# A change to a kernel

A Trainium2 kernel in raw Bass. Each change is traced through the code before it is run; then its result is given, and at the end why.

## The inputs

From the reference program:

~~~python
D_MODEL = 1024
BATCH = 1
SEQ = 512
DEPTH = 2
N_EVEN = (DEPTH + 1) // 2
N_ODD = DEPTH // 2
EPS = 1e-6
D_FF = 2816
N_MEM = 256
XA_HEADS = 4
XA_HEAD_DIM = D_MODEL // XA_HEADS
A_HEADS = 8
A_HEAD_DIM = 64
A_WIDTH = A_HEADS * A_HEAD_DIM
KV_RANK = 256
IDX_HEADS = 8
IDX_DIM = 64
TOPK_MAX = 256
Q_BLOCK = 128
B_WIDTH = D_MODEL - A_WIDTH
B_BLOCKS = 8
B_BLOCK_DIM = B_WIDTH // B_BLOCKS
CONV_W = 4
LRU_C = 8.0
EVEN_SPLITS = (A_WIDTH, KV_RANK, IDX_HEADS * IDX_DIM, IDX_DIM, IDX_HEADS, B_WIDTH, B_WIDTH)
EVEN_IN = sum(EVEN_SPLITS)
GLA_HEADS = 4
GLA_DK = D_MODEL // 2
GLA_DV = D_MODEL
GLA_DKH = GLA_DK // GLA_HEADS
GLA_DVH = GLA_DV // GLA_HEADS
GLA_GATE_RANK = 16
GLA_TAU = 16.0
GLA_CHUNK = 64
ODD_SPLITS = (GLA_DK, GLA_DK, GLA_DV, GLA_GATE_RANK, GLA_DV)
ODD_IN = sum(ODD_SPLITS)
N_FFN1_PRE, N_FFN1_POST, N_MIX_PRE, N_MIX_POST, N_XA_PRE, N_XA_POST, N_MEM_NORM, N_FFN2_PRE, N_FFN2_POST = range(9)
N_NORMS = 9
~~~

The reference program's inputs, by name, type and shape:

~~~text
x: float32 [1, 512, 1024]
mem: float32 [1, 256, 1024]
norms: float32 [2, 9, 1024]
ffn_w_gu: float32 [2, 2, 1024, 5632]
ffn_w_down: float32 [2, 2, 2816, 1024]
xa_w_q: float32 [2, 1024, 1024]
xa_w_kv: float32 [2, 1024, 2048]
xa_w_o: float32 [2, 1024, 1024]
ev_w_in: float32 [1, 1024, 2376]
ev_kv_norm: float32 [1, 256]
ev_w_uk: float32 [1, 256, 512]
ev_w_uv: float32 [1, 256, 512]
ev_conv_w: float32 [1, 4, 512]
ev_conv_b: float32 [1, 512]
ev_w_ra: float32 [1, 8, 64, 64]
ev_b_ra: float32 [1, 8, 64]
ev_w_ri: float32 [1, 8, 64, 64]
ev_b_ri: float32 [1, 8, 64]
ev_lam: float32 [1, 512]
ev_w_out: float32 [1, 1024, 1024]
od_w_in: float32 [1, 1024, 3088]
od_w_g2: float32 [1, 16, 512]
od_b_g: float32 [1, 512]
od_head_norm: float32 [1, 256]
od_w_out: float32 [1, 1024, 1024]
~~~

## The kernel

This version passes the check below. Parts that the changes do not touch are left out, as marked.

~~~python
import math
import numpy as np
import concourse.bass as bass
from concourse import mybir
from contextlib import ExitStack
DM, SEQ, NMEM = 1024, 512, 256
DFF = 2816
P = 128
KT = DM // P
TT = SEQ // P
FT = DFF // P
MT = NMEM // P
EPS = 1e-6
UB = 8
UW = UB * P
# ... lines 16 to 28 left out
PLAIN = 2
SEVEN = FT - PLAIN
# ... lines 31 to 43 left out
UNITS = {
    "ffn": [("gate_up", 2 * FT), ("down", len(DOWN))],
# ... lines 46 to 64 left out
def trunk(nc, parts, x, mem, wstream, cols, gains, post_gains, mem_gains, head_gain, w_ra, w_ri, w_g2, out):
    f32, f32r = mybir.dt.float32, mybir.dt.float32r
    ALU, ACT, AX = mybir.AluOpType, mybir.ActivationFunctionType, mybir.AxisListType
    U, NU = unit_starts(parts)
    NP = len(parts)
    ctx = ExitStack()
    with ctx:
# ... lines 72 to 89 left out
        with ExitStack() as early:
            early.enter_context(nc.sbuf_tensor("x_upper", [P, KT, SEQ], f32r))
            w_late_x = early.enter_context(nc.sbuf_tensor("w_late_x", [P, 2, UW], f32r))
        x_both = sb("x_both", [P, 2, KT, SEQ], f32r)
        x_hi, x_lo = x_both[:, 0, :, :], x_both[:, 1, :, :]
        w_raw = sb("w_raw", [P, 2, UW])
        w_hi = sb("w_hi", [P, SLOTS, UW], f32r)
        w_lo = sb("w_lo", [P, SLOTS, UW], f32r)
# ... lines 98 to 106 left out
        with ExitStack() as own:
# ... lines 108 to 112 left out
            w_raw_odd = part_sb("w_raw_odd", [P, 2, UW])
        with ExitStack() as own:
            w_late = [own.enter_context(nc.sbuf_tensor(f"w_late{n}", [P, 2, UW], f32r)) for n in range(LATE)]
        with ExitStack() as own:
# ... lines 117 to 122 left out
            w_late_c = [part_sb("w_late_c0", [P, 2, UW], f32r)]
# ... lines 124 to 136 left out
            w_late_c += [part_sb(f"w_late_c{n}", [P, 2, UW], f32r) for n in range(1, LATE)]
# ... lines 138 to 192 left out
        w_hi_ready = sem("w_hi_ready")
        w_ready = sem("w_ready")
# ... lines 195 to 284 left out
        for i, (kind, _, _) in enumerate(parts):
            for seg, k in UNITS[kind]:
                for q in range(k):
                    u = U[i, seg] + q
                    KIND.append(kind)
                    if seg == "gate_up" and q >= 2 * PLAIN:
# ... lines 291 to 309 left out
        for i, (kind, _, _) in enumerate(parts):
            for seg, k in UNITS[kind]:
                for q in range(k):
# ... lines 313 to 317 left out
                    if seg == "gate_up" and q >= 2 * PLAIN:
# ... lines 319 to 378 left out
        def split_hi(act, v):
# ... lines 380 to 382 left out
            nc.scalar.activation(weights(v)[0], raw(v), ACT.Copy).then_inc(w_hi_ready, 1)
        def split_lo(dve, v):
            dve.wait_ge(w_hi_ready, v + 1)
            wh, wl = weights(v)
            nc.vector.tensor_tensor(wl, raw(v), wh.bitcast(f32), ALU.subtract).then_inc(w_ready, 1)
# ... lines 388 to 397 left out
        def half_slots(i, first, n):
            s, c = (SLOT[U[i, "gate_up"]] + first // 2) % SLOTS, first % 2 * SEQ
            return w_hi[:, s, c:c + n * SEQ], w_lo[:, s, c:c + n * SEQ]
        def pair_raw(par):
            return (w_raw if par == 0 else w_raw_odd)[:, :, :].rearrange("p a b -> p (a b)")
        def sums(par):
            return f[:, 2 * par:2 * par + 2, :].rearrange("p a b -> p (a b)")
        def pair_count(it, par, per, base):
            return it * (2 * per) + (per * par + base)
# ... lines 407 to 415 left out
        def pair_in(i, it, par, n):
            u = U[i, "gate_up"] + 2 * PLAIN + 2 * par + n
            return it * 16 + (RAW_COUNT[u] - PLAIN // 2) * 16
# ... lines 419 to 425 left out
        SEVENS = [nffn[i] * SEVEN - PLAIN for i in range(NP)]
# ... lines 427 to 430 left out
        def unit_tile(pe, v, like, dst, xh, xl):
            pe.wait_ge(w_ready, v + 1)
# ... lines 433 to 512 left out
        def _(sp):
# ... lines 514 to 521 left out
            for i, (kind, _, _) in enumerate(parts):
                for seg, k in UNITS[kind]:
                    for u in range(max(2, U[i, seg]), U[i, seg] + k):
                        if seg == "down":
                            at = DOWN[u - U[i, seg]]
                            if at == ("block", 1, 0):
                                sp.wait_ge(w_free, U[i, "gate_up"] + 2 * PLAIN + 2)
# ... lines 529 to 531 left out
                            elif at == ("row", 1, BT):
                                sp.wait_ge(w_free, U[i, seg] - 2 + 3)
                                for k in range(BU):
                                    if k == 1:
                                        sp.wait_ge(prod, 5 * (SEVENS[i] + FT))
                                    sp.dma_start(AT22[k], block_rows(i, FT // 2 + BU + k)).then_inc(block_in[1], 16)
                            elif at == ("row", 0, BT):
                                sp.wait_ge(w_ready, U[i, seg] + DOWN.index(("block", 7, BU - 1)) + 1)
# ... lines 540 to 543 left out
                        if RAW[u] >= 2 and u < U[i, seg] + 2 * PLAIN + 4:
                            sp.wait_ge(w_free, U[i, seg] + 3)
                        else:
                            sp.wait_ge(w_ready, RAW_BEFORE[u] + 1)
# ... lines 548 to 557 left out
        def _(pool):
# ... lines 559 to 565 left out
            def even(i):
                count = [0]
                def link(ins):
                    count[0] += 1
                    ins.then_inc(e["pool_link"], 1)
                    pool.wait_ge(e["pool_link"], count[0])
                nc.gpsimd.memset(e_bd[:, :, :, :], 0.0).then_inc(e["bd0"], 1)
                nc.gpsimd.memset(e_xb[:, :, 0:CONV - 1], 0.0).then_inc(e["pad"], 1)
                link(nc.gpsimd.memset(e_tri[:, :], 0.0))
                nc.gpsimd.affine_select(out=e_tri[:, :], in_=e_tri[:, :], compare_op=ALU.is_ge, fill=MASKED, base=0,
                                        pattern=[[-1, P]], channel_multiplier=1).then_inc(e["tri"], 1)
                def fill(b):
                    pool.wait_ge(e["acc"], IH * b)
                    diag = e_sc[:, b - 1, b * P:(b + 1) * P]
                    nc.gpsimd.affine_select(out=diag, in_=diag, compare_op=ALU.is_ge, fill=NOT_CAUSAL, base=0,
                                            pattern=[[-1, P]], channel_multiplier=1).then_inc(e["filled"], 1)
                def conv(c):
                    pool.wait_ge(p_free, PT0[i, "x_b"] + c + 3)
                    w0 = COLS["conv_w"] + c * CONV
                    b0 = COLS["conv_b"] + c
                    for k in range(CONV):
                        if k == 0:
                            link(nc.gpsimd.tensor_scalar(e_xc[:, c, :], e_xb[:, c, 0:SEQ], col[:, w0:w0 + 1],
                                                         col[:, b0:b0 + 1], ALU.mult, ALU.add))
                        else:
                            link(nc.gpsimd.tensor_tensor(tmp[:, 3, :], e_xb[:, c, k:k + SEQ],
                                                         col[:, w0 + k:w0 + k + 1].to_broadcast([P, SEQ]), ALU.mult))
                            ins = nc.gpsimd.tensor_tensor(e_xc[:, c, :], e_xc[:, c, :], tmp[:, 3, :], ALU.add)
                            if k < CONV - 1:
                                link(ins)
                            else:
                                ins.then_inc(e["conv"], 1)
                fill(1)
                conv(0)
                conv(1)
                fill(2)
                conv(2)
                conv(3)
                def lower(v):
                    pool.wait_ge(w_hi_ready, v + 1)
                    pool.wait_ge(w_ready, v)
                    wh, wl = weights(v)
                    nc.gpsimd.tensor_tensor(wl, raw(v), wh.bitcast(f32), ALU.subtract).then_inc(w_ready, 1)
                for v in range(U[i, "x_b"] + 3 + AHEAD, U[i, "q"] + 1 + AHEAD):
                    lower(v)
                    if v == U[i, "x_b"] + 3 + AHEAD:
                        fill(3)
                for c in range(LRUT):
                    T, R, Z = f_r[:, c, :], tmp[:, c, :], e_t[:, c % 2, :]
                    pool.wait_ge(e["sig"], LRUT + c + 1)
                    nc.gpsimd.tensor_tensor(e_xc[:, c, :], e_xc[:, c, :], f_i[:, c, :], ALU.mult).then_inc(e["t2"], 1)
                    pool.wait_ge(e["tanh"], c + 1)
                    link(nc.gpsimd.tensor_scalar(R, R, 0.5, 0.5, ALU.mult, ALU.add))
                    link(nc.gpsimd.tensor_tensor(Z, T, R, ALU.mult))
                    link(nc.gpsimd.tensor_tensor(Z, Z, R, ALU.add))
                    link(nc.gpsimd.tensor_scalar(Z, Z, -1.0, 2.0, ALU.mult, ALU.add))
                    link(nc.gpsimd.tensor_tensor(R, R, Z, ALU.mult))
                    pool.wait_ge(e["t2"], c + 1)
                    nc.gpsimd.tensor_scalar(f_i[:, c, :], R, 2.0, -1.0, ALU.mult, ALU.add).then_inc(e["bv"], 1)
                    if c < 2:
                        lower(U[i, "q"] + 1 + c + AHEAD)
                def poly(c):
                    G, Z = e_gate[:, c, :], e_t[:, c % 2, :]
                    pool.wait_ge(p_free, PT0[i, "gate"] + c + 3)
                    if c >= 2:
                        pool.wait_ge(e["gelu"], c - 1)
                    link(nc.gpsimd.tensor_tensor(Z, G, G, ALU.mult))
                    link(nc.gpsimd.tensor_scalar(Z, Z, 0.044715, 1.0, ALU.mult, ALU.add))
                    nc.gpsimd.tensor_tensor(Z, Z, G, ALU.mult).then_inc(e["poly"], 1)
                poly(0)
                poly(1)
                for c in range(LRUT):
                    pool.wait_ge(e["sqrt"], c + 1)
                    link(nc.gpsimd.tensor_tensor(tmp[:, c, :], e_root[c], tmp[:, c, :], ALU.mult))
                    nc.gpsimd.tensor_tensor(e_xc[:, c, :], tmp[:, c, :], e_xc[:, c, :], ALU.mult)\
                        .then_inc(e["prod"], 1)
# ... lines 642 to 648 stand in the diff
                    pool.wait_ge(u_add, pair_count(it, par, 1, s0 + 1))
                    k5 = tmp[:, 0:1, :]
                    nc.gpsimd.tensor_tensor(act_tile(it, par)[:, 1:2, :], k5[:, :, 0:HB], k5[:, :, HB:SEQ], ALU.add)\
                        .then_inc(u_sum, 1)
# ... lines 653 to 662 stand in the diff
                pool.wait_ge(gs["keep"], 1)
                nc.gpsimd.memset(g_keep[:, :].rearrange("p (c t) -> p c t", t=P)[:, :, 0:1], 0.0)\
                    .then_inc(gs["keep"], 1)
                nc.gpsimd.memset(g_mask[:, :], 1.0).then_inc(gs["mask"], 1)
                pool.wait_ge(gs["mask"], 1)
                nc.gpsimd.affine_select(out=g_mask[:, :], in_=g_mask[:, :], compare_op=ALU.is_ge, fill=0.0, base=0,
                                        pattern=[[1, P]], channel_multiplier=-1).then_inc(gs["mask"], 1)
                nc.gpsimd.memset(g_att[:, :, :], 0.0).then_inc(gs["zero"], 1)
            for i in range(NP):
                if i > 0 and parts[i][0] in ("even", "gla"):
                    pool.wait_ge(h_ready, TT * i)
                if parts[i][0] == "ffn":
                    ffn(i)
                elif parts[i][0] == "even":
                    even(i)
                elif parts[i][0] == "gla":
                    gla(i)
        @block.scalar
        def _(act):
            nc.scalar.dma_start(gain_row, gains[0:1, :]).then_inc(row_in, 16)
            nc.scalar.dma_start(col[:, :], cols).then_inc(cols_in, 16)
            act.sem_inc(p_free, 2)
            def post_square(i, hf, t):
                u0, nu = OUT[i]
                if t < TT - 1:
                    act.wait_ge(o_full, (TT - 1) * (2 * i + hf) + t + 1)
                elif parts[i][0] == "ffn":
                    act.wait_ge(w_free, u0 + (len(DOWN) if hf else DOWN_FIRST) + 2)
                else:
                    act.wait_ge(w_free, u0 + nu * (hf + 1) + 2)
                if TT * 2 * i + TT * hf + t > 0:
                    act.wait_ge(o_sq, TT * (2 * i + hf) + t)
                at = 24 + 4 * hf + t
                nc.scalar.activation(tmp[:, 0, :], out_bank(i, hf, t), ACT.Square,
                                     scale=(2.0 if parts[i][0] == "ffn" else 1.0) / 32,
                                     accum_out=stat[:, i + 1, at:at + 1]).then_inc(o_sq, 1)
            def post(i, t):
                post_square(i - 1, 1, t)
                post_mean(i, t)
            def post_mean(i, t):
                if feeds_selection(i):
                    act.wait_ge(full_ssq, TT * (i - 1) + t + 1)
                    bias = eps[:, 1:2]
                else:
                    act.wait_ge(half_ssq, sum(not feeds_selection(k) for k in range(1, i + 1)))
                    act.wait_ge(o_sq, TT * (2 * i - 1) + t + 1)
                    bias = stat[:, i, t:t + 1]
                nc.scalar.activation(stat[:, i, 4 + t:5 + t], stat[:, i, 28 + t:29 + t], ACT.Sqrt,
                                     bias=bias).then_inc(post_root, 1)
            def next_gain(i):
                nc.scalar.dma_start(gain_bc[:, :], gains[i + 1:i + 2, :].to_broadcast([P, DM])).then_inc(gain_in, 16)
            def norm(i):
                if i == 0:
                    act.preload_act_table(ACT.Sqrt)
                    act.wait_ge(consts, 5)
                def square(t):
                    if i > 0:
                        act.wait_ge(h_ready, TT * (i - 1) + t + 1)
                    else:
                        act.wait_ge(x_in[t], 16)
                    if i + t > 0:
                        act.wait_ge(h_sq, TT * i + t)
                    nc.scalar.activation(tmp[:, 0:2, :].rearrange("p a b -> p (a b)"), h[:, t, :], ACT.Square,
                                         scale=1.0 / 32, accum_out=stat[:, i, 12 + t:13 + t]).then_inc(h_sq, 1)
                    act.wait_ge(h_sq, TT * i + t + 1)
                    nc.scalar.activation(stat[:, i, 16 + t:17 + t], stat[:, i, 12 + t:13 + t], ACT.Sqrt,
                                         bias=eps[:, 0:1]).then_inc(pre_root, 1)
                def upper(t):
                    for b in range(2):
                        act.wait_ge(xT_ready, 2 * TT * i + 2 * t + b + 1)
                        nc.scalar.activation(x_hi[:, 4 * b:4 * b + 4, t * P:(t + 1) * P],
                                             turn_bank(i, t, b).rearrange("p (k c) -> p k c", k=4),
                                             ACT.Copy).then_inc(x_hi_ready, 1)
# ... lines 736 to 806 left out
            def ffn(i):
                n0, u0, s0, d0 = nffn[i] * FT, U[i, "gate_up"], SEVENS[i], U[i, "down"]
# ... lines 809 to 817 left out
                def plain_upper(it, par):
                    act.wait_ge(w_in[2 * par + 1], pair_in(i, it, par, 0))
                    nc.scalar.activation(half_slots(i, 0, 2)[0], pair_raw(par)[:, UW:2 * UW], ACT.Copy)\
                        .then_inc(w_hi_ready, 1)
                def sum_upper(it, par, n, place=None):
                    S = sums(par) if place is None else place
                    act.wait_ge(s_sum, pair_count(it, par, 3, 3 * s0 + 2 + n))
                    nc.scalar.activation(half_slots(i, 2 + 2 * n, 2)[0], S[:, n * UW:(n + 1) * UW], ACT.Copy)\
                        .then_inc(s_hi_ready, 1)
                def last_upper(par):
                    nc.scalar.activation(half_slots(i, 6, 1)[0], pair_raw(par)[:, SEQ:UW], ACT.Copy)\
                        .then_inc(w_hi_ready, 1)
                def keep(it, par, place, src, n):
                    act.wait_ge(prod, pair_count(it, par, 5, 5 * s0 + (1, 2, 3, 4)[n]))
                    if n < 2:
                        act.wait_ge(g_sum, pair_count(it, par, 2, 2 * s0 + 1 + n))
                    else:
                        act.wait_ge(gu_free, n0 + PLAIN + 2)
                        act.wait_ge(u_sum, pair_count(it, par, 1, s0 + 2))
                    nc.scalar.activation(place, bank(SETS[par][src]), ACT.Copy).then_inc(kept, 1)
                def pair_silu(it, par):
                    act.wait_ge(g_fold, pair_count(it, par, 1, s0 + 1))
                    nc.scalar.activation(g_both, g_both, ACT.Silu).then_inc(silu_ready, 1)
                def period(it, par):
                    nxt = (it + par, 1 - par)
                    keep(it, par, K1, 0, 0)
                    act.wait_ge(w_free, pair_count(it, par, 2, u0 + 3))
                    plain_upper(*nxt)
                    keep(it, par, K2, 0, 1)
                    keep(it, par, K5, 1, 2)
                    sum_upper(*nxt, 0)
                    keep(it, par, K3, 0, 3)
                    act.wait_ge(prod, pair_count(it, par, 5, 5 * s0 + 5))
                    sum_upper(*nxt, 1)
                    act.wait_ge(w_free, pair_count(it, par, 2, u0 + 4))
                    last_upper(1 - par)
                    pair_silu(it, par)
                first = (PLAIN // 2, 0)
# ... lines 856 to 869 left out
                with act.Fori(PLAIN // 2, FT // 2 - 1) as it:
                    period(it, 0)
                    period(it, 1)
                period(FT // 2 - 1, 0)
                it, par = FT // 2 - 1, 1
                act.wait_ge(gu_free, n0 + BT + 2)
                act.wait_ge(s_ready, pair_count(it, 0, 2, 2 * s0 + 2))
# ... lines 877 to 879 left out
                split_hi(act, d0)
                keep(it, par, K2, 0, 1)
                keep(it, par, K5, 1, 2)
                split_hi(act, d0 + 1)
                keep(it, par, K3, 0, 3)
                act.wait_ge(prod, 5 * (s0 + FT))
                split_hi(act, d0 + 2)
                pair_silu(it, par)
                act.wait_ge(w_free, d0 + 2)
                act.wait_ge(gu_free, n0 + 2 * BT + 2)
                form_upper(i, 2)
                split_hi(act, d0 + 3)
# ... lines 892 to 898 left out
            def down_upper(i, p):
# ... lines 900 to 909 left out
                nc.scalar.activation(weights(v)[0].rearrange("p (a b) -> p a b", b=HB), T_PLACE[n][k],
                                     ACT.Copy).then_inc(w_hi_ready, 1)
            def down(i):
                d0, n0 = U[i, "down"], nffn[i] * FT
                act.preload_act_table(ACT.Sqrt)
                act.wait_ge(w_free, d0 + 2)
                act.wait_ge(a_sum, 4 * nffn[i] + A_SUMS[5])
                form_upper(i, 5)
                for p in range(len(DOWN)):
# ... lines 919 to 921 left out
                    elif p == 6:
                        act.wait_ge(w_free, d0 + DOWN.index(("block", 2, BU - 1)) + 3)
# ... lines 924 to 951 left out
                    for q in SPLITS.get(p, ()):
                        if q < len(DOWN):
                            down_upper(i, q)
                        elif d0 + q < NU:
                            split_hi(act, d0 + q)
# ... lines 957 to 1315 left out
        def _(dve):
# ... lines 1317 to 1349 left out
            def norm(i):
# ... lines 1351 to 1369 left out
                def lower(t):
                    for b in range(2):
                        dve.wait_ge(x_hi_ready, 2 * TT * i + 2 * t + b + 1)
                        xh = x_hi[:, 4 * b:4 * b + 4, t * P:(t + 1) * P]
                        nc.vector.tensor_tensor(x_lo[:, 4 * b:4 * b + 4, t * P:(t + 1) * P],
                                                turn_bank(i, t, b).rearrange("p (k c) -> p k c", k=4),
                                                xh.bitcast(f32), ALU.subtract).then_inc(x_ready, 1)
# ... lines 1377 to 1401 left out
                    scale(0)
                    keys(1)
                    scale(1)
                    update(i, 3)
                    keys(2)
                    scale(2)
                    keys(3)
                    keys(4)
                    lower(0)
                    scale(3)
                    keys(5)
                    keys(6)
                    lower(1)
                    keys(7)
                    lower(2)
                    keys(8)
                    keys(9)
                    return lower
                else:
                    post(i, 0)
                    update(i, 0)
                    scale(0)
                    post(i, 1)
                    update(i, 1)
                    scale(1)
                    lower(0)
                    lower(1)
                    post(i, 2)
                    update(i, 2)
                    post(i, 3)
                    update(i, 3)
                    scale(2)
                    scale(3)
                    lower(2)
                    lower(3)
            def last_update():
                for t in range(TT - 1):
                    post(NP, t)
                    update(NP, t)
                post(NP, TT - 1)
                update(NP, TT - 1, slice(0, SEQ))
                update(NP, TT - 1, slice(SEQ, 2 * SEQ))
            def ffn(i):
                n0, u0, s0, d0 = nffn[i] * FT, U[i, "gate_up"], SEVENS[i], U[i, "down"]
                def t_form(n, a, op, b):
                    dve.wait_ge(t_sum, 4 * nffn[i] + n) if n else dve.wait_ge(xf_ready, 2 * TT * (nffn[i] + 1))
                    nc.vector.tensor_tensor(xf_block(n), a, b, op).then_inc(t_sum, 1)
                def t_lower(n):
                    dve.wait_ge(t_hi_ready, 4 * nffn[i] + n + 1)
                    nc.vector.tensor_tensor(by_tile(t_lo, n), xf_tiles(n), by_tile(t_hi, n).bitcast(f32), ALU.subtract)\
                        .then_inc(t_ready, 1)
                def mul(j):
                    dve.wait_ge(silu_ready, n0 + j + 1)
                    nc.vector.tensor_tensor(act_raw[:, j, :], bank(2 * (j % 2) + 1), tmp[:, j % 2, :], ALU.mult)\
                        .then_inc(gu_free, 1)
                def first_sums(it, par, place=None):
                    R, S = pair_raw(par), sums(par) if place is None else place
                    for n in range(2):
                        dve.wait_ge(w_in[2 * par + 1 - n], pair_in(i, it, par, n))
                    nc.vector.tensor_tensor(S[:, SEQ:3 * SEQ].rearrange("p (a b) -> p a b", a=2),
                                            R[:, 0:SEQ].rearrange("p (a b) -> p a b", a=1).to_broadcast([P, 2, SEQ]),
                                            R[:, SEQ:3 * SEQ].rearrange("p (a b) -> p a b", a=2), ALU.subtract)\
                        .then_inc(s_sum, 1)
                def second_sum(it, par, place=None):
                    R, S = pair_raw(par), sums(par) if place is None else place
                    dve.wait_ge(s_sum, pair_count(it, par, 3, 3 * s0 + 1))
                    nc.vector.tensor_tensor(S[:, 0:SEQ], R[:, UW:UW + SEQ], S[:, SEQ:2 * SEQ], ALU.subtract)\
                        .then_inc(s_sum, 1)
                def third_sum(it, par, place=None):
                    R, S = pair_raw(par), sums(par) if place is None else place
                    dve.wait_ge(s_sum, pair_count(it, par, 3, 3 * s0 + 2))
                    nc.vector.tensor_tensor(S[:, 3 * SEQ:4 * SEQ], R[:, UW + SEQ:2 * UW], S[:, 0:SEQ], ALU.subtract)\
# ... lines 1474 to 1479 stand in the diff
                def sum_lower(it, par, n, place=None):
                    S = sums(par) if place is None else place
                    dve.wait_ge(s_hi_ready, pair_count(it, par, 2, 2 * s0 + 1 + n))
                    wh, wl = half_slots(i, 2 + 2 * n, 2)
                    nc.vector.tensor_tensor(wl, S[:, n * UW:(n + 1) * UW], wh.bitcast(f32), ALU.subtract)\
                        .then_inc(s_ready, 1)
                def last_lower(it, par):
                    dve.wait_ge(w_hi_ready, pair_count(it, par, 2, u0 + 2))
                    wh, wl = half_slots(i, 6, 1)
                    nc.vector.tensor_tensor(wl, pair_raw(par)[:, SEQ:UW], wh.bitcast(f32), ALU.subtract)\
                        .then_inc(w_ready, 1)
                def gate_first(it, par):
                    dve.wait_ge(kept, pair_count(it, par, 4, 4 * s0 + 1))
                    dve.wait_ge(w_free, pair_count(it, par, 2, u0 + 3))
                    dve.wait_ge(gu_free, pair_count(it, par, 1, n0 + 2))
                    nc.vector.tensor_tensor(g_parts[:, 0, :], bank(SETS[par][2]), K1, ALU.add).then_inc(g_sum, 1)
                def gate_second(it, par):
                    dve.wait_ge(prod, pair_count(it, par, 5, 5 * s0 + 5))
                    nc.vector.tensor_tensor(g_parts[:, 1, :], bank(SETS[par][1]), K2, ALU.add).then_inc(g_sum, 1)
                def up_first(it, par):
                    dve.wait_ge(w_free, pair_count(it, par, 2, u0 + 4))
                    b = SETS[par][0]
                    nc.vector.tensor_reduce(act_tile(it, par)[:, 0, :], bank(b).rearrange("p (a c) -> p c a", a=2),
                                            AX.X, ALU.add).then_inc(u_first, 1)
                def pair_product(it, par):
                    up_first(it, par)
                    pair_mul(it, par)
                def pair_mul(it, par):
                    dve.wait_ge(silu_ready, pair_count(it, par, 1, n0 + 1))
                    dve.wait_ge(u_sum, pair_count(it, par, 1, s0 + 3))
                    dve.wait_ge(u_first, pair_count(it, par, 1, s0 + 1))
                    tile = act_tile(it, par)
                    nc.vector.tensor_tensor(tile, tile, g_both, ALU.mult).then_inc(gu_free, 1)
                def period(it, par, front):
                    nxt = (it + par, 1 - par)
                    front()
                    first_sums(*nxt)
                    second_sum(*nxt)
                    gate_first(it, par)
                    third_sum(*nxt)
                    plain_lower(*nxt)
# ... lines 1521 to 1527 stand in the diff
                    second_sum(*first, first_place)
                    third_sum(*first, first_place)
                if i > 0:
                    weight_sums()
                t_form(0, xf_part(0, 1), ALU.subtract, xf_part(0, 0))
                t_form(1, xf_part(1, 1), ALU.add, xf_part(0, 1))
                t_form(2, xf_part(1, 1), ALU.add, xf_part(0, 0))
                t_form(3, xf_part(1, 0), ALU.subtract, xf_part(1, 1))
                if i == 0:
                    weight_sums()
                plain_lower(*first)
                mul(0)
                t_lower(2)
                t_lower(0)
                sum_lower(*first, 0, first_place)
                t_lower(1)
                sum_lower(*first, 1, first_place)
                t_lower(3)
                last_lower(*first)
                mul(1)
                dve.wait_ge(t_ready, 4 * (nffn[i] + 1))
                it, par = first
                first_sums(it, 1)
                second_sum(it, 1)
                gate_first(it, 0)
                third_sum(it, 1)
                plain_lower(it, 1)
# ... lines 1555 to 1561 stand in the diff
                it = FT // 2 - 1
                pair_product(it, 0)
                dve.wait_ge(s_ready, pair_count(it, 1, 2, 2 * s0 + 2))
                form_lower(i, 1)
# ... lines 1566 to 1571 stand in the diff
                first_t(i, 1)
                split_lo(dve, d0 + 1)
                gate_second(it, 1)
                first_t(i, 2)
                split_lo(dve, d0 + 2)
                up_first(it, 1)
                pair_mul(it, 1)
                dve.wait_ge(gu_free, n0 + FT + 2)
                nc.vector.tensor_tensor(a_raw(5), a_block(1, 0), a_block(1, 1), ALU.add).then_inc(a_sum, 1)
                form_lower(i, 2)
                split_lo(dve, d0 + 3)
                down(i)
            def form_lower(i, n):
                dve.wait_ge(a_hi, a_count(i, n))
                hi, lo = a_form(n)
                nc.vector.tensor_tensor(lo, a_raw(n), hi.bitcast(f32), ALU.subtract).then_inc(a_ready, 1)
            def first_t(i, k):
                v = U[i, "down"] + k
                dve.wait_ge(w_in[RAW[v]], RAW_COUNT[v] * 16)
                nc.vector.tensor_tensor(T_PLACE[5][k], AT12[k],
                                        raw(v).rearrange("p (a b) -> p a b", b=HB), ALU.subtract).then_inc(w_sum, 1)
            def down_lower(i, p):
                v = U[i, "down"] + p
                what, n, k = DOWN[p]
                if what == "row" or n < 3:
                    split_lo(dve, v)
                    return
                dve.wait_ge(w_hi_ready, v + 1)
                wh, wl = (w.rearrange("p (a b) -> p a b", b=HB) for w in weights(v))
                nc.vector.tensor_tensor(wl, T_PLACE[n][k], wh.bitcast(f32), ALU.subtract).then_inc(w_ready, 1)
            def down(i):
                d0 = U[i, "down"]
                def t_second():
                    dve.wait_ge(block_in[1], 16 * BU * (nffn[i] + 1))
                    dve.wait_ge(w_ready, d0 + DOWN.index(("block", 5, BU - 1)) + 1)
                    for k in range(BU):
                        t = T_PLACE[6][k]
                        nc.vector.tensor_tensor(t, AT22[k], t, ALU.subtract).then_inc(w_sum, 1)
                def t_third():
                    for k in range(BU):
                        t = T_PLACE[7][k]
                        nc.vector.tensor_tensor(t, AT22[k], t, ALU.subtract).then_inc(w_sum, 1)
                def t_fourth():
                    dve.wait_ge(block_in[2], 16 * BU * (nffn[i] + 1))
                    dve.wait_ge(w_ready, d0 + DOWN.index(("block", 6, BU - 1)) + 1)
                    for k in range(BU):
                        t = T_PLACE[4][k]
                        nc.vector.tensor_tensor(t, AT12[k], t, ALU.subtract).then_inc(w_sum, 1)
                def put(b, n):
                    part = ps[:, b:b + 2, :]
                    nc.vector.tensor_tensor(part, part, kept_place(n), ALU.add).then_inc(d_sum, 1)
                for p in range(len(DOWN)):
                    if p == 0:
                        form_lower(i, 5)
                    elif p == 2:
                        dve.wait_ge(a_sum, 4 * nffn[i] + 1)
                        nc.vector.tensor_tensor(a_raw(7), a_block(0, 0), a_block(1, 0), ALU.subtract).then_inc(a_sum, 1)
                    elif p == 3:
                        dve.wait_ge(a_sum, 4 * nffn[i] + 2)
                        nc.vector.tensor_tensor(a_raw(6), a_raw(5), a_block(0, 0), ALU.subtract).then_inc(a_sum, 1)
                    elif p == 4:
                        act_lower(i, BT)
                    elif p == 6:
                        t_second()
                        form_lower(i, 6)
                    elif p == 8:
                        act_lower(i, BT + 1)
                    elif p == 9:
                        t_third()
                    elif p == 10:
                        form_lower(i, 7)
                    elif p == 11:
                        dve.wait_ge(a_sum, 4 * nffn[i] + 3)
                        dve.wait_ge(a_ready, a_count(i, 2))
                        nc.vector.tensor_tensor(a_raw(3), a_block(0, 1), a_raw(6), ALU.subtract).then_inc(a_sum, 1)
                    elif p == 12:
                        dve.wait_ge(d_kept, 4 * nffn[i] + 1)
                        dve.wait_ge(w_free, d0 + DOWN.index(("block", 2, BU - 1)) + 3)
# ... lines 1650 to 1658 left out
                    elif p == 23:
                        dve.wait_ge(d_kept, 4 * nffn[i] + 4)
                        dve.wait_ge(w_free, d0 + DOWN.index(("block", 3, BU - 1)) + 3)
# ... lines 1662 to 1669 left out
                    for q in SPLITS.get(p, ()):
                        if q < len(DOWN):
                            down_lower(i, q)
                        elif d0 + q < NU:
                            split_lo(dve, d0 + q)
            def act_lower(i, q):
                dve.wait_ge(act_hi_ready, nffn[i] * ROWS + q - BT + 1)
                nc.vector.tensor_tensor(act_lo[:, 2 * q:2 * q + 2, :], act_raw[:, 2 * q:2 * q + 2, :],
                                        act_hi[:, 2 * q:2 * q + 2, :].bitcast(f32), ALU.subtract).then_inc(act_ready, 1)
# ... lines 1679 to 1689 left out
            def mem_lower(i):
                c = ncross[i + 1]
                for m in range(MT):
                    for b in range(2):
                        dve.wait_ge(memT_hi, 4 * c + 2 * m + b + 1)
                        nc.vector.tensor_tensor(c_mem_lo[:, 4 * b:4 * b + 4, m * P:(m + 1) * P],
                                                bank(4 + 2 * m + b).rearrange("p (k c) -> p k c", k=4),
                                                c_mem_hi[:, 4 * b:4 * b + 4, m * P:(m + 1) * P].bitcast(f32),
                                                ALU.subtract).then_inc(memT_used, 1)
# ... lines 1699 to 1722 left out
            def cross(i, lower):
                c = ncross[i]
                def key_lo(n):
                    dve.wait_ge(k_hi, 2 * c + n + 1)
                    at = slice(4 * n, 4 * n + 4)
                    nc.vector.tensor_tensor(c_k_lo[:, at, :], c_kT[:, at, :], c_k_hi[:, at, :].bitcast(f32),
                                            ALU.subtract).then_inc(k_lo, 1)
                def value_lo(hf):
                    dve.wait_ge(v_hi, 2 * c + hf + 1)
                    at = slice(hf * SEQ, (hf + 1) * SEQ)
                    nc.vector.tensor_tensor(c_v_lo[:, :, at], ps[:, 2 - 2 * hf:4 - 2 * hf, :],
                                            c_v_hi[:, :, at].bitcast(f32), ALU.subtract).then_inc(v_ready, 1)
# ... lines 1735 to 1746 left out
                def query(j):
                    dve.wait_ge(q_hi, KT * c + j + 1)
                    nc.vector.tensor_tensor(c_q_lo[:, j % 4, :], proj_bank(i, PT0[i, "q"] + j),
                                            c_q_hi[:, j % 4, :].bitcast(f32), ALU.subtract).then_inc(p_free, 1)
                    split_lo(dve, U[i, "q"] + j + AHEAD)
                def outs(g):
                    for o in range(2):
                        dve.wait_ge(at_ohi, O0[i] + 2 * g + o + 1)
                        nc.vector.tensor_tensor(c_olo[:, 2 * g + o, :], bank(4 + o),
                                                c_ohi[:, 2 * g + o, :].bitcast(f32), ALU.subtract).then_inc(at_olo, 1)
                for j in range(3):
                    query(j)
                for m in range(N // 2 + 1):
# ... lines 1760 to 1778 left out
                    if m >= 1:
                        for step in (2 * m - 2, 2 * m - 1):
# ... lines 1781 to 1783 left out
                            nc.vector.tensor_tensor(c_p_lo[:, g % 2, :, at],
                                                    bank(2 + step % 2)[:, 0:MT * P]
                                                    .rearrange("p (k c) -> p k c", k=MT),
                                                    c_p_hi[:, g % 2, :, at].bitcast(f32), ALU.subtract)\
# ... lines 1788 to 1791 left out
            def even(i):
# ... lines 1793 to 1858 left out
                for k in range(2):
                    dve.wait_ge(e["ck_hi"], k + 1)
                    nc.vector.tensor_tensor(e_ck_lo[:, k, :], e_ck[:, k, :], e_ck_hi[:, k, :].bitcast(f32),
                                            ALU.subtract).then_inc(e["ck_ready"], 1)
                take(7)
                a0, o0, N = A0[i], O0[i], AH * TT
                def lower_out(n):
# ... lines 1866 to 1868 left out
                    nc.vector.tensor_tensor(x_lo[:, 2 * j:2 * j + 2, at],
                                            bank(4 + n).rearrange("p (k c) -> p k c", k=2),
                                            x_hi[:, 2 * j:2 * j + 2, at].bitcast(f32), ALU.subtract).then_inc(at_olo, 1)
# ... lines 1872 to 1884 left out
                def lower_y(c):
                    dve.wait_ge(e["y_hi"], c + 1)
                    nc.vector.tensor_tensor(x_lo[:, 4 + c, :], e_xc[:, c, :], x_hi[:, 4 + c, :].bitcast(f32),
                                            ALU.subtract).then_inc(e["y_ready"], 1)
                dve.wait_ge(e["tri"], 1)
                sums = e_st[:, 0:16].rearrange("p (s k) -> p s k", k=4)
                for m in range(N // 2 + 1):
# ... lines 1892 to 1918 left out
                    if m == 0:
                        dve.wait_ge(w_ready, U[i, "q"] + 3 + AHEAD)
# ... lines 1921 to 1941 left out
            def gla(i):
                dve.wait_ge(gs["lr_hi"], 2)
                nc.vector.tensor_tensor(g_lr[32:32 + GR, :], bank(PT0[i, "g_lr"] % 2)[0:GR, :],
                                        g_lr[0:GR, :].bitcast(f32), ALU.subtract).then_inc(p_free, 1)
                dve.wait_ge(gs["w2_hi"], 1)
                nc.vector.tensor_tensor(g_w2[64:64 + GR, :], g_t[64:64 + GR, 0, :], g_w2[64:64 + GR, :].bitcast(f32),
                                        ALU.subtract).then_inc(gs["w2_ready"], 1)
# ... lines 1949 to 1952 left out
                def gate_sums(n):
# ... lines 1954 to 1956 left out
                    link(nc.vector.scalar_tensor_tensor(tmp[:, 1, :], g_kr[:, n, :], 0.0, tmp[:, 0, :],
                                                        ALU.min, ALU.subtract))
# ... lines 1959 to 1962 left out
                    nc.vector.tensor_tensor(tiled, G[:, :, P - 1:P].to_broadcast([P, TT, P]), G, ALU.subtract)\
                        .then_inc(gs["G"], 1)
                    nc.vector.tensor_tensor(tmp[:, 1, :].rearrange("p (c t) -> p c t", t=P), G,
                                            G[:, :, CH - 1:CH].to_broadcast([P, TT, P]), ALU.subtract)\
# ... lines 1967 to 2044 left out
            def gated_lower(T):
                for b in range(2):
                    dve.wait_ge(gs["y_hi"], 2 * T + b + 1)
                    y = tmp[:, 2 * (T % 2) + b, :].rearrange("p (k c) -> p k c", k=4)
                    nc.vector.tensor_tensor(x_lo[:, 4 * b:4 * b + 4, T * P:(T + 1) * P], y,
                                            x_hi[:, 4 * b:4 * b + 4, T * P:(T + 1) * P].bitcast(f32),
                                            ALU.subtract).then_inc(gs["y_ready"], 1)
# ... lines 2052 to 2063 left out
        def _(pe):
# ... lines 2065 to 2082 left out
            def norm(i, banks):
                u0, h0 = U[i, UNITS[parts[i][0]][0][0]], SEQ // 2
                def half_unit(q, hf):
# ... lines 2086 to 2088 left out
                    pe.wait_ge(w_ready, u + 1)
# ... lines 2090 to 2122 left out
            def ffn(i):
                n0, u0 = nffn[i] * FT, U[i, "gate_up"]
                pe.wait_ge(gu_free, n0 + 2)
                norm(i, (0, 1, 2, 3))
                def product(n, dst, start):
                    wh, wl = half_slots(i, n, 1)
# ... lines 2129 to 2136 left out
                def seven(it, par):
                    s0 = SEVENS[i]
                    a, b, c = (bank(n).rearrange("p (a b) -> p a b", a=2) for n in SETS[par])
                    pe.wait_ge(gu_free, pair_count(it, par, 1, n0 + 1))
                    pe.wait_ge(w_ready, pair_count(it, par, 2, u0 + 1))
                    product(0, a, True).then_inc(prod, 1)
                    product(1, c, True).then_inc(w_free, 1)
                    pe.wait_ge(s_ready, pair_count(it, par, 2, 2 * s0 + 1))
                    pe.wait_ge(kept, pair_count(it, par, 4, 4 * s0 + 1))
# ... lines 2146 to 2151 left out
                    pe.wait_ge(s_ready, pair_count(it, par, 2, 2 * s0 + 2))
                    pe.wait_ge(kept, pair_count(it, par, 4, 4 * s0 + 2))
# ... lines 2154 to 2156 left out
                    pe.wait_ge(kept, pair_count(it, par, 4, 4 * s0 + 3))
                    product(5, b, False).then_inc(prod, 1)
                    pe.wait_ge(w_ready, pair_count(it, par, 2, u0 + 2))
                    pe.wait_ge(kept, pair_count(it, par, 4, 4 * s0 + 4))
# ... lines 2161 to 2164 left out
                with pe.Fori(PLAIN // 2, FT // 2) as it:
# ... lines 2166 to 2168 left out
            def down(i):
                d0, n0 = U[i, "down"], nffn[i] * FT
# ... lines 2171 to 2175 left out
                def block_part(n, k, start):
                    v = d0 + DOWN.index(("block", n, k))
                    pe.wait_ge(w_ready, v + 1)
# ... lines 2179 to 2190 left out
                def row_tile(hf, q, t, start, stop):
                    wh, wl = weights(d0 + DOWN.index(("row", hf, q)))
# ... lines 2193 to 2197 left out
                def row(hf, q, tiles, starting=(), ready=None):
                    pe.wait_ge(act_ready, nffn[i] * ROWS + q - BT + 1)
                    pe.wait_ge(w_ready, d0 + DOWN.index(("row", hf, q)) + 1)
# ... lines 2201 to 2224 left out
                pe.wait_ge(w_ready, d0 + len(DOWN))
# ... lines 2226 to 2236 left out
            def output(i, seg, nu, src_hi, src_lo, halves=(0, 1), tile_ready=None):
# ... lines 2238 to 2247 left out
                for hf in halves:
# ... lines 2249 to 2252 left out
                    if by_tile:
                        pe.wait_ge(w_ready, u0 + by_tile)
# ... lines 2255 to 2260 left out
                    for q in range(by_tile, nu - late):
                        if parts[i][0] == "ffn":
                            pe.wait_ge(act_ready, nffn[i] * (FT // 2) + q + 1)
                        pe.wait_ge(w_ready, u0 + hf * nu + q + 1)
# ... lines 2265 to 2271 left out
                    if late:
                        pe.wait_ge(w_ready, u0 + (hf + 1) * nu)
# ... lines 2274 to 2295 left out
            def values(i, seg, group, units, off, xh, xl, tiles, b0):
                for q in range(units):
                    v = U[i, seg] + off + q
                    pe.wait_ge(w_ready, v + 1)
# ... lines 2300 to 2318 left out
            def cross(i):
# ... lines 2320 to 2334 left out
                def query(n):
# ... lines 2336 to 2338 left out
                    if half == 0:
                        pe.wait_ge(p_free, q0 + j + 1)
                        pe.wait_ge(w_ready, u + 1)
# ... lines 2342 to 2371 left out
                def pieces(*which):
                    for q, t in which:
                        pe.wait_ge(w_ready, u0 + q + 1)
# ... lines 2375 to 2425 left out
            def even(i):
# ... lines 2427 to 2430 left out
                def blocks(seg, first, n):
                    for q in range(first, first + n):
                        j, b = divmod(q, UB)
                        u, t = U[i, seg] + j, PT0[i, seg] + j
                        if b == 0:
                            pe.wait_ge(p_free, t + 1)
                            pe.wait_ge(w_ready, u + 1)
# ... lines 2438 to 2491 left out
                pe.wait_ge(w_ready, u + 1)
# ... lines 2493 to 2534 left out
                def out_tile(q, t):
                    pe.wait_ge(w_ready, u0 + q + 1)
# ... lines 2537 to 2656 left out
def square_units(w):
    K, N = w.shape
    kb = -(-K // UW) * UB
    padded = np.zeros((kb * P, N), w.dtype)
    padded[:K] = w
    return padded.reshape(kb // UB, UB, P, N // P, P).transpose(3, 0, 2, 1, 4).reshape(-1, P, UW)
# ... lines 2663 to 2666 left out
def row_units(w):
    K, N = w.shape
    return w.reshape(K // (2 * P), 2, P, N // 512, 512).transpose(3, 0, 2, 1, 4).reshape(-1, P, UW)
def weight_stream(a, parts):
    units = []
    for kind, l, k in parts:
        if kind == "ffn":
            gu = square_units(a["ffn_w_gu"][l, k])
            units.append(gu.reshape(2, FT, P, UW).transpose(1, 0, 2, 3).reshape(-1, P, UW))
# ... lines 2676 to 2680 left out
        elif kind == "even":
# ... lines 2682 to 2686 left out
            uk = a["ev_w_uk"][e].reshape(2, P, 4, P).transpose(1, 2, 0, 3).reshape(1, P, UW)
# ... lines 2688 to 2724 left out
~~~

## The check

Each version is built for the chip and then run in the instruction-level simulator with its race detector on. The run must end, and the outputs must be finite and agree with the reference within bounds. A version can fail by a data race, a semaphore race, a deadlock, NaN or inf, wrong values, a read of memory that it has not written, or a refusal by the build. The simulator fills memory that was never written with NaN and refuses most reads of bytes that still belong to an earlier tile.

## Change 1, to the kernel above

~~~diff
--- before.py
+++ after.py
@@ -642,7 +642,7 @@
                 poly(2)
                 poly(3)
             def ffn(i):
-                s0 = SEVENS[i]
+                s0, u0 = SEVENS[i], U[i, "gate_up"]
                 def up_second(it, par):
                     pool.wait_ge(kept, pair_count(it, par, 4, 4 * s0 + 4))
                     nc.gpsimd.tensor_tensor(K5, K5, K3, ALU.add).then_inc(u_add, 1)
@@ -653,10 +653,22 @@
                 def gate_fold(it, par):
                     pool.wait_ge(g_sum, pair_count(it, par, 2, 2 * s0 + 4))
                     nc.gpsimd.tensor_tensor(g_both, g_both, g_rest, ALU.add).then_inc(g_fold, 1)
-                with pool.Fori(PLAIN // 2, FT // 2) as it:
-                    for par in range(2):
-                        up_second(it, par)
-                        gate_fold(it, par)
+                def last_lower(it, par):
+                    pool.wait_ge(w_hi_ready, pair_count(it, par, 2, u0 + 2))
+                    pool.wait_ge(w_ready, pair_count(it, par, 2, u0 + 1))
+                    wh, wl = half_slots(i, 6, 1)
+                    nc.gpsimd.tensor_tensor(wl, pair_raw(par)[:, SEQ:UW], wh.bitcast(f32), ALU.subtract)\
+                        .then_inc(w_ready, 1)
+                def period(it, par, more=True):
+                    up_second(it, par)
+                    gate_fold(it, par)
+                    if more:
+                        last_lower(it + par, 1 - par)
+                with pool.Fori(PLAIN // 2, FT // 2 - 1) as it:
+                    period(it, 0)
+                    period(it, 1)
+                period(FT // 2 - 1, 0)
+                period(FT // 2 - 1, 1, False)
             def gla(i):
                 nc.gpsimd.memset(g_t[:, 0, :], 0.0).then_inc(gs["w2_zero"], 1)
                 nc.gpsimd.memset(g_keep[:, :], 1.0).then_inc(gs["keep"], 1)
@@ -1474,6 +1486,7 @@
                         .then_inc(s_sum, 1)
                 def plain_lower(it, par):
                     dve.wait_ge(w_hi_ready, pair_count(it, par, 2, u0 + 1))
+                    dve.wait_ge(w_ready, pair_count(it, par, 2, u0))
                     wh, wl = half_slots(i, 0, 2)
                     nc.vector.tensor_tensor(wl, pair_raw(par)[:, UW:2 * UW], wh.bitcast(f32), ALU.subtract)\
                         .then_inc(w_ready, 1)
@@ -1521,7 +1534,6 @@
                     sum_lower(*nxt, 0)
                     gate_second(it, par)
                     sum_lower(*nxt, 1)
-                    last_lower(*nxt)
                 first = (PLAIN // 2, 0)
                 def weight_sums():
                     first_sums(*first, first_place)
@@ -1555,7 +1567,6 @@
                 sum_lower(it, 1, 0)
                 gate_second(it, 0)
                 sum_lower(it, 1, 1)
-                last_lower(it, 1)
                 with dve.Fori(PLAIN // 2, FT // 2 - 1) as it:
                     period(it, 1, lambda: pair_product(it, 0))
                     period(it + 1, 0, lambda: pair_product(it, 1))
@@ -1566,6 +1577,7 @@
                 dve.wait_ge(prod, 5 * (s0 + FT) - 4)
                 dve.wait_ge(block_in[0], 16 * BU * (nffn[i] + 1))
                 first_t(i, 0)
+                dve.wait_ge(w_ready, d0)
                 split_lo(dve, d0)
                 dve.wait_ge(gu_free, n0 + FT + 1)
                 gate_first(it, 1)
~~~

### Trace

1. Hunks in order.
 - Pool `ffn` gains `u0`.
 - Pool gains `last_lower`: it waits on `w_hi_ready` and `w_ready`, reads `pair_raw(par)[:, SEQ:UW]` and `w_hi` half slot 6, writes `w_lo` half slot 6, and increments `w_ready`. The loop becomes `period` over it = 1..9, then two static periods at it = 10.
 - DVE `plain_lower` gains a wait on `w_ready` at `u0` plus two per pair.
 - DVE `period` loses `last_lower(*nxt)`.
 - The DVE static section loses `last_lower(it, 1)`.
 - The DVE tail gains `dve.wait_ge(w_ready, d0)` after `first_t(i, 0)`.

2. Coverage. Write j = 2·it + par; FT = 22 and PLAIN = 2, so the seven-product pairs are j = 2..21. DVE still runs `last_lower(*first)` for j = 2. Pool `period(1,0)` lowers (1,1), j = 3. `period(1,1)` lowers (2,0), j = 4. In the middle, `period(5,1)` lowers (6,0), j = 12. `period(9,1)` lowers j = 20, static `period(10,0)` lowers j = 21, and `period(10,1,False)` lowers none. Each pair is lowered exactly once.

3. Counts on `w_ready`. `plain_lower` of pair j brings it to u0+2j+1 and `last_lower` to u0+2j+2. `pair_count(it, par, 2, u0+1)` is u0+4it+2par+1 = u0+2j+1, so Pool waits for exactly the plain increment of its own pair. `plain_lower` waits for u0+2j, the previous pair's last. For j = 2 that is u0+4, the four plain units, whose increments must already precede u0+5 for PE's counts to hold. For j = 3 it is u0+6, from DVE's own `last_lower(*first)`. For j = 21 the last increment reaches u0+44 = d0.

4. Is there a semaphore race now that two engines increment `w_ready` inside `ffn`? Each increment that follows one by the other engine is preceded by a wait for the value just before it: DVE's plain by the new line, Pool's by `pool.wait_ge(w_ready, ...)`. At the exit, `dve.wait_ge(w_ready, d0)` stands before `split_lo(dve, d0)`; `first_t` increments only `w_sum`. The chain is total, so no threshold can be met by a different set of increments.

5. Is there a cycle? Pool's lowering of j+1 follows `up_second(j)` and `gate_fold(j)`. The first needs `kept` from ACT `keep K3`; the second needs `g_sum` from `gate_second(j)`, which DVE issues in period j. `gate_fold` asks for `2 * s0 + 4`, two more than two increments per pair give. `keep` of K1 asks for +1 on `g_sum` before `gate_first` of the same pair can run, so an initial 2 is implied in omitted lines; +4 is then this pair's second sum. The lowering also needs ACT `last_upper(j+1)`, issued before `pair_silu(j)` and gated by `w_free` u0+2j+4, PE's last product of pair j. That product needs `last_lower(j)`, one period earlier. DVE's `plain_lower(j+1)` in period j needs Pool's `last_lower(j)`, issued in Pool period j-1. Every dependence runs backward in pair number or forward within a period.

6. The same question at the first trip. PE's pair 2 needs u0+6, supplied by DVE's kept `last_lower(*first)`. Pool period (1,0) needs `gate_second(it, 0)`, which the DVE static section issues with no wait on pair 3's last increment. `plain_lower(it, 1)` asks only u0+6. Later, `pair_product(1,0)` waits on silu and `u_sum`, neither of which waits on Pool's lowering of pair 3. Progress holds.

7. The same question at the tail. DVE waits for `s_ready` of pair 21, then `prod` at 5(s0+22)-4, the first product of pair 21, which needs only `plain_lower` at u0+43. Then comes `w_ready >= d0`, from Pool `period(10,0)`. Its gates are `kept` of pair 20, `gate_second(10,0)` in the DVE loop's last trip, ACT `last_upper(1)` and plain u0+43. All are issued before this point. No hang.

8. Raw buffer reuse. SP refills with `sp.wait_ge(w_ready, RAW_BEFORE[u] + 1)`. `pair_in` with `w_in[2*par+1-n]` puts the first unit in the half UW:2UW, so its refill needs the plain increment, still on DVE after `third_sum`. The other half needs the last increment, now Pool's. Pool waited for `w_hi_ready` (ACT's read done) and for `plain_lower`, behind `first_sums`, whose completion `second_sum` awaited through `s_sum`. All readers are covered transitively.

9. Does Pool read raw bytes before the DMA lands? Pool has no `w_in` wait, but `plain_lower` of that pair comes after `first_sums`, which waited on both `w_in` semaphores. The order arrives through `w_ready` u0+2j+1.

10. Half slot 6 is the same place for every pair. ACT's `last_upper` waits for `w_free` after PE's last product, and PE had waited for `w_ready` u0+2j+2, now Pool's completion. So Pool's read of `wh` ends before ACT overwrites it. Pool's write of `wl` waits for `w_hi_ready`, hence for PE's reads. The DVE write for pair 2 precedes Pool's first through the same chain.

11. Waits that left with the removed calls: only `w_hi_ready` u0+2j+2, which implied PE was done with pair j-1. `up_first` carries its own `w_free` wait, `gate_first` carries `kept`, `w_free` and `gu_free`, and `pair_mul` waits on silu, which ACT issues after `last_upper`. On the PE side, the wait before product 6 formerly also implied DVE's `gate_second(j-1)` and `sum_lower(j,1)`. The latter has its own `s_ready` wait. The former reads the other parity's banks, and that set is rewritten only after `gu_free` from `pair_mul(j-1)`. The `SETS` values are not printed.

12. Work on DVE now unordered with Pool's lowering of pair 21 includes `form_lower(i, 1)` and `first_t(i, 0)`, both before the new tail wait. Could they write `w_raw_odd[:, SEQ:UW]` or half slot 6? Half slot 6 is still to be read by PE's product 6, so the passing schedule already forbids its overwrite there. The address of `T_PLACE[5][0]` is in omitted lines and cannot be settled. ACT's tail was never ordered behind `last_lower`, since it waited only for `s_ready`.

13. Legality. Operands are SBUF only, fp32 minus bitcast fp32 into f32r, the same form as Pool's `lower` in `even`. The Trainium skill's GPSIMD reference denies Pool PSUM, and none is touched. Its warning about consecutive Pool instructions concerns partitions written by a different core; this elementwise work reads and writes the same partitions, and `gate_fold` touches other buffers. `half_slots` and `pair_raw` live at trunk scope, and `it + par` is an expression already used in loop waits.

14. Weighing. Coverage, counts, both semaphore chains and the buffer reuse close. The riskiest new access is Pool's read of `pair_raw(par)[:, SEQ:UW]` against the DMA refill, closed by `sp.wait_ge(w_ready, RAW_BEFORE[u] + 1)` with the chained increments. The residual doubt is the unseen placement in step 12, which would show as a data race. The forecast is a pass.

Verdict before the run: it passes the check (chance of passing: 87 in 100).

### Result

The version passed the check. It also gave the right result on a Trainium2 chip.

## Why change 1 passed

A near version failed with a semaphore race:

~~~text
SemaphoreRace: PE (I-8585) waits for semaphore $105 w_ready >= 44, which can be met by Pool (I-938) (incremented it to 44) and also by DVE (I-4942) (incremented it to 45): on hardware the wait may pass after either.
~~~

From that version to this one:

~~~diff
--- before.py
+++ after.py
@@ -1578,4 +1578,5 @@
                 dve.wait_ge(block_in[0], 16 * BU * (nffn[i] + 1))
                 first_t(i, 0)
+                dve.wait_ge(w_ready, d0)
                 split_lo(dve, d0)
                 dve.wait_ge(gu_free, n0 + FT + 1)
~~~

Moving `last_lower` to Pool gives `w_ready` two incrementing engines inside `ffn`. It holds because each increment that follows one by the other engine waits for the value before it; DVE's `last_lower(*first)` has no such wait and needs none, since it follows `plain_lower(*first)` on the same engine. Pool's `last_lower` waits for u0+2j+1, where j is the pair number 2·it+par. DVE's `plain_lower` waits for u0+2j. At the exit, `dve.wait_ge(w_ready, d0)` stands before `split_lo(dve, d0)`.

The exit is where the near version broke. For pair 21 the count is u0+43 after `plain_lower`, and Pool must bring it to u0+44 = d0. PE waits for that value before the last product. `split_lo(dve, d0)` itself waits only for `w_hi_ready`, which ACT alone raises. While `last_lower` was on DVE, it came earlier on the same engine. After the move nothing but the new line orders the two.

The near version lacks only that line. Its message has PE waiting for `w_ready >= 44`, met by Pool's increment to 44 or DVE's to 45. With u0 = 0 that is d0 = 44, so the pair is likely `last_lower` of pair 21 and `split_lo(dve, d0)`. If DVE came first, PE could read half slot 6 of `w_lo` before Pool wrote it. The deciding rule, that a wait must not be met by different unordered increments, comes from the message. The near version on a chip: not run.

The trace in hindsight. The forecast was right. Step 4 decided it, naming the exit wait before `split_lo(dve, d0)`; step 3's counts recount correctly.

Step 12 is false: "ACT's tail was never ordered behind `last_lower`, since it waited only for `s_ready`". The tail also waits for `gu_free` and later runs `act.wait_ge(w_free, d0 + 2)`. That is u0+46, the count of pair 21's last product (2·21+4), which PE issues after its `w_ready` wait for u0+44. The work after that wait is ordered behind `last_lower`.

Step 7 is too narrow where it says that the first product of pair 21 "needs only `plain_lower` at u0+43": PE's `seven` also waits for `gu_free` at n0+22. Two `gu_free` increments per ffn trip of the pair loop put that value at an earlier pair's `pair_mul`, so the finding of no hang stands.

The address of `T_PLACE[5][0]` in step 12 and the `SETS` banks in step 11 rested on left-out lines. The simulator's pass shows no race there in this build, and the chip run gave right values. Step 5's initial 2 on `g_sum` was inferred.

To carry over. When some increments of a counted semaphore move to another engine, check at every handover, the exit to the next section included, that each increment is ordered after the increments before it, as by a wait for the previous value, or after each wait that does not count it.
